# A change to a kernel

A Trainium2 kernel in raw Bass. Each change is traced through the code before it is run; then its result is given, and at the end why.

## The inputs

From the reference program:

~~~python
D_MODEL = 1024
BATCH = 1
SEQ = 512
DEPTH = 2
MIX_WIDTH = D_MODEL
CONV_WIDTH = MIX_WIDTH // 2
CONV_GROUPS = 8
CONV_K = 3
RET_HEADS = 4
RET_WIDTH = MIX_WIDTH - CONV_WIDTH
RET_HEAD_DIM = RET_WIDTH // RET_HEADS
CHUNK = 128
D_FF = 4 * D_MODEL
ROPE_BASE = 10000.0
EPS = 1e-6
N_MOD = 6
IN_SIZES = (CONV_WIDTH, CONV_WIDTH, CONV_WIDTH, RET_WIDTH, RET_WIDTH, RET_WIDTH, RET_WIDTH)
IN_COLS = sum(IN_SIZES)
IN_SPLITS = [int(s) for s in np.cumsum(IN_SIZES)[:-1]]
kernel_name = "hybrid_shortconv_retention_adaln_trunk"
_drawn_inputs = setup_inputs
def setup_inputs(seed: int = 0) -> dict:
    key = jax.random.key(seed)
    ks = jax.random.split(key, 14)
    f32 = jnp.float32
    x = jax.random.normal(ks[0], (BATCH, SEQ, D_MODEL), f32)
    c = jax.random.normal(ks[1], (BATCH, D_MODEL), f32)
    norm1_g = 1.0 + 0.05 * jax.random.normal(ks[2], (DEPTH, D_MODEL), f32)
    w_in = jax.random.normal(ks[3], (DEPTH, D_MODEL, IN_COLS), f32) * D_MODEL ** -0.5
    conv_w = jax.random.normal(ks[4], (DEPTH, CONV_K, CONV_WIDTH), f32) * CONV_K ** -0.5
    ret_norm_g = 1.0 + 0.05 * jax.random.normal(ks[5], (DEPTH, RET_WIDTH), f32)
    w_out = jax.random.normal(ks[6], (DEPTH, MIX_WIDTH, D_MODEL), f32) * MIX_WIDTH ** -0.5
    norm2_g = 1.0 + 0.05 * jax.random.normal(ks[7], (DEPTH, D_MODEL), f32)
    w_up = jax.random.normal(ks[8], (DEPTH, D_MODEL, D_FF), f32) * D_MODEL ** -0.5
    w_down = jax.random.normal(ks[9], (DEPTH, D_FF, D_MODEL), f32) * D_FF ** -0.5
    w_ada = jax.random.normal(ks[10], (DEPTH, D_MODEL, N_MOD * D_MODEL), f32) * (0.5 * D_MODEL ** -0.5)
    b_ada = 0.02 * jax.random.normal(ks[11], (DEPTH, N_MOD * D_MODEL), f32)
    final_g = 1.0 + 0.05 * jax.random.normal(ks[12], (D_MODEL,), f32)
    return {"x": x, "c": c, "norm1_g": norm1_g, "w_in": w_in, "conv_w": conv_w,
            "ret_norm_g": ret_norm_g, "w_out": w_out, "norm2_g": norm2_g,
            "w_up": w_up, "w_down": w_down, "w_ada": w_ada, "b_ada": b_ada,
            "final_g": final_g}
def setup_inputs(seed=0):
    import zlib
    import numpy as np
    out = dict(_drawn_inputs(seed))
    spreads = {}
    factors = {'ret_norm_g': 5.365}
    for name, (base, spread) in spreads.items():
        noise = np.random.default_rng([zlib.crc32(name.encode()), seed]).standard_normal(out[name].shape)
        drawn = base * np.exp(spread * noise) if base else spread * noise
        out[name] = __import__('jax').numpy.asarray(drawn.astype(out[name].dtype))
    for name, factor in factors.items():
        out[name] = (out[name] * factor).astype(out[name].dtype)
    return out
~~~

## The kernel

This version passes the check below. Parts that the changes do not touch are left out, as marked.

~~~python
from contextlib import ExitStack
import concourse.bass as bass
from concourse import mybir
P = 128
D = 1024
T = 512
DEPTH = 2
KT = D // P
HEADS = 4
EPS = 1e-6
SLOTS = 4
UNITS = 100
STEPS = UNITS // SLOTS
MODS = 6 * KT
TOKEN_TILES = T // P
HALVES = (slice(0, T // 2), slice(T // 2, T))
WHOLE = slice(0, T)
HALVES_D = (slice(0, D // 2), slice(D // 2, D))
SQ_MIX, SQ_MLP = 4 + 2 * 4, 2 * KT
SQ = SQ_MIX + SQ_MLP
# ... lines 21 to 32 stand in the diff
ED = ED_LAST + 2 * KT
XS_H, XS_Y, XS_H2, XS_U = 0, 16, 24, 40
XS = 72
C_G1, C_G2, C_CONV, C_RET = 0, 8, 16, 28
PARAMS = 32
M_GATE1, M_SH2, M_SC2, M_GATE2 = range(2 * KT, MODS, KT)
F32 = mybir.dt.float32
F32R = mybir.dt.float32r
# ... lines 41 to 43 left out
def trunk(nc, xT, c_cols, weights, ada, params, bias, final_g, identity, tables, outT):
    with ExitStack() as ctx:
# ... lines 46 to 92 left out
        h_hi = sb("h_hi", [P, KT, T], F32R)
        h_lo = sb("h_lo", [P, KT, T], F32R)
        w_raw = sb("w_raw", [P, SLOTS, D])
# ... lines 96 to 126 left out
        buf_a = sb("buf_a", [P, 2, T])
# ... lines 128 to 133 left out
        ps = ctx.enter_context(nc.psum_tensor("ps", [P, 8, T], F32))
# ... lines 135 to 141 left out
        S1, S2, S3, S4 = range(4)
        T1, T2, T3, T4 = range(4)
        C11, M7, C12, C21 = range(4)
        rinv = ps[:, RMS, :]
        c_row = ps[:, 6:8, :].rearrange("p a t -> p (a t)")
# ... lines 147 to 164 left out
        mod_added = sem("mod_added")
        evac_act = sem("evac_act")
# ... lines 167 to 174 left out
        pair_ps = sem("pair_ps")
        pair_copied = sem("pair_copied")
        c2_added = sem("c2_added")
        s_raw, s_hi_done, s_split = sem("s_raw"), sem("s_hi_done"), sem("s_split")
# ... lines 179 to 197 left out
        def _(sp):
            def load_weight(l, step, j):
                u = l * UNITS + step * SLOTS + (SLOTS + j)
                sp.wait_ge(w_lo_done, u + 1)
                sp.dma_start(w_raw[:, j, :], weights[bass.ds(below(u, DEPTH * UNITS), 1), :, :].rearrange("a p n -> p (a n)")
                             ).then_inc(w_in[j], 16)
            def load_ada(b, slot, since):
                sp.wait_ge(ada_done, b + (SLOTS - since + 1))
                sp.dma_start(ada_raw[:, slot, :],
                             ada[bass.ds(below(b + FIRST_MODS, DEPTH * MODS), 1), :, :].rearrange("a p n -> p (a n)")
                             ).then_inc(ada_in[slot], 16)
            def load_step(l, step, adas, b, since=SLOTS):
                for j in range(SLOTS):
                    load_weight(l, step, j)
                    for a in range(j * adas // SLOTS, (j + 1) * adas // SLOTS):
                        load_ada(b + a, a % since, since)
# ... lines 214 to 238 left out
            with sp.Fori(0, DEPTH) as l:
                b0 = l * MODS
                for j in range(SLOTS):
                    load_weight(l, 0, j)
                with sp.If(l < 1):
                    at = slice(HEADS * T, HEADS * T + 2 * T)
                    sp.dma_start(tab[:, at], tables[:, at]).then_inc(rope_in, 16)
                for j in range(SLOTS):
                    load_ada(b0 + j, j, SLOTS)
                at = slice(0, HEADS * T)
                sp.dma_start(tab[:, at], tables[:, at]).then_inc(decay_in, 16)
                load_step(l, 1, 4, b0 + 4)
                load_step(l, 2, 4, b0 + 8)
                with sp.Fori(0, HEADS) as i:
                    load_step(l, i + 3, 2, b0 + i * 2 + 12, since=2)
                for j in range(SLOTS):
                    load_weight(l, 7, j)
                    load_ada(b0 + (20 + j), j, 2 if j < 2 else SLOTS)
                for j in range(SLOTS):
                    load_ada(b0 + (24 + j), j, SLOTS)
                load_step(l, 8, 0, 0)
                for j in range(SLOTS):
                    load_ada(b0 + (28 + j), j, SLOTS)
                load_step(l, 9, 0, 0)
                load_step(l, 10, 0, 0)
                with sp.Fori(0, 3) as i:
                    for q in range(4):
                        def rows():
                            with sp.If(l < DEPTH - 1):
                                for a in range(2):
                                    load_ada(b0 + i * 6 + (32 + 2 * q + a), a, 2)
                        load_step(l, i * 4 + (11 + q), 0, 0)
                        if q < 2:
                            rows()
                        if q == 2:
                            with sp.If(i < 2):
                                rows()
                load_step(l, 23, 0, 0)
# ... lines 277 to 285 left out
        def _(pe):
# ... lines 287 to 292 left out
            def unit(u, j, bank, hi, lo, k0=0, first=True, last=True):
                pe.wait_ge(w_lo_done, u + (SLOTS + 1))
                for k in range(KT):
                    mm = three(bank, j, k, hi[:, k0 + k, :], lo[:, k0 + k, :], first and k == 0, last and k == KT - 1)
                mm.then_inc(pe_unit, 1)
# ... lines 298 to 323 left out
            def v_end(k0, tiles, xs=None):
                for units in ((0, 2), (2, 4)):
                    for k in range(k0, KT):
                        if xs is not None and units[0] == 0:
                            pe.wait_ge(xs_lo, xs + (k + 1))
# ... lines 329 to 333 left out
            def v_step(u, xs, n, added):
                for units in ((0, 2), (2, 4)):
                    for j in range(*units):
                        pe.wait_ge(w_lo_done, u + (j + SLOTS + 1))
                    for part in ([0, 1],) if units[0] == 0 else ([0], [1]):
                        for k in range(KT):
                            if units[0] == 0:
                                pe.wait_ge(xs_lo, xs + (k + 1))
# ... lines 342 to 350 left out
                for k in range(4):
                    pe.wait_ge(xs_lo, xs + (KT + k + 1))
# ... lines 353 to 387 left out
            def down(u, u_split, evac, group):
                pe.wait_ge(xs_lo, u_split)
                for j in (2, 3):
                    pe.wait_ge(w_lo_done, u + (j + SLOTS + 1))
                    if j == 2:
                        pe.wait_ge(evac_dve, evac)
                    for m in range(2):
                        for k in range(CHUNK):
                            mm = three(2 * j + m, j, CHUNK * m + k, u_hi[:, CHUNK * group + k, :],
                                       u_lo[:, CHUNK * group + k, :], k == 0, k == CHUNK - 1)
                    mm.then_inc(pe_unit, 1)
# ... lines 399 to 412 left out
            def pair(u, l, p, evac):
# ... lines 414 to 439 left out
                mixed(C12, s_hi[:, S1, :], s_lo[:, S1, :], T1).then_inc(pair_ps, 1)
                pe.wait_ge(w_lo_done, u + (SLOTS + 2))
                mixed(C21, w_hi[:, 1, T:2 * T], w_lo[:, 1, T:2 * T], T4).then_inc(pair_ps, 1)
                pe.wait_ge(s_split, l * (4 * PAIRS) + p * 4 + 4)
                pe.wait_ge(pair_copied, l * (4 * PAIRS) + p * 4 + 4)
                product(C12, s_hi[:, S4, :], s_lo[:, S4, :], lambda k: h_hi[:, 4 + k, HALVES[1]],
                        lambda k: h_lo[:, 4 + k, HALVES[1]]).then_inc(pe_unit, 2)
# ... lines 447 to 465 left out
            with pe.Fori(0, DEPTH) as l:
                u0, ea, ed, xs = l * UNITS, l * EA, l * ED, l * XS
                for j in range(2 * SLOTS):
                    if j in (2, 3):
                        pe.wait_ge(v_centered, l * TOKEN_TILES + j)
                    elif j >= SLOTS:
                        pe.wait_ge(evac_act, ea + (EA_QK + j - SLOTS + 1))
                    unit(u0 + (U_QK + j), j % SLOTS, QK_BANK[j % SLOTS], h_hi, h_lo)
                with pe.Fori(0, HEADS) as h:
                    uh = u0 + h * SLOTS + U_HEAD
                    pe.wait_ge(evac_act, ea + h * 2 + (EA_HEAD - 1))
# ... lines 477 to 493 left out
                    pe.wait_ge(evac_act, ea + h * 2 + EA_HEAD)
# ... lines 495 to 503 left out
                    pe.wait_ge(evac_dve, ed + h * 2 + 1)
# ... lines 505 to 508 left out
                    pe.wait_ge(evac_dve, ed + h * 2 + 2)
                    unit(uh + 3, 3, 3, h_hi, h_lo)
                for k0, k1 in ((0, 6), (6, KT)):
                    for j in range(SLOTS):
                        if k0 == 0:
                            pe.wait_ge(w_lo_done, u0 + (U_OUT + j + SLOTS + 1))
                        for k in range(k0, k1):
                            if j == 0:
                                pe.wait_ge(xs_lo, xs + (XS_Y + k + 1))
# ... lines 518 to 521 left out
                for half in range(2):
                    for j in range(SLOTS):
                        if half == 0:
                            pe.wait_ge(w_lo_done, u0 + (U_OUT + SLOTS + j + SLOTS + 1))
                        if half or j >= 2:
                            pe.wait_ge(evac_dve, ed + (2 + ED_OUT + (j + 3 if half else j - 1)))
                        unit_half(j, OUT_BANK[half][j], half, y_hi, y_lo)
                        if half and j == 0:
                            mean_squares(n, 0, added + (SQ_MIX - SLOTS))
# ... lines 531 to 545 stand in the diff
                pe.wait_ge(evac_act, ea + EA)
                pe.wait_ge(c2_added, l * (2 * PAIRS) + (2 * PAIRS + 4))
                pe.wait_ge(xs_lo, xs + (XS_U + 32))
                for half in range(2):
                    for j in range(SLOTS):
                        if half == 0:
                            pe.wait_ge(w_lo_done, u0 + (U_LAST + j + SLOTS + 1))
                        down_half(j, half, ed + (2 + ED_LAST))
                        if half and j == 0:
                            mean_squares(n, 0, added + KT)
                        if half and j == 1:
                            spread(n, 0, HALVES[0])
# ... lines 558 to 563 left out
        def _(act):
            def split_hi(l, step, j, cols=slice(0, D)):
                u = l * UNITS + step * SLOTS + (SLOTS + j)
                act.wait_ge(w_in[j], (l * STEPS + step) * 16 + 32)
                act.wait_ge(pe_unit, u + 1)
                nc.scalar.copy(w_hi[:, j, cols], w_raw[:, j, cols]).then_inc(w_hi_done, 1)
            def pe_has(l, u):
                act.wait_ge(pe_unit, l * UNITS + u + (SLOTS + 1))
# ... lines 572 to 586 left out
            def square(added, s, xk, at=WHOLE):
                act.wait_ge(ssum_added, added + s + 1)
                nc.scalar.activation(buf_a[:, s % 2, at], xk, ACT.Square).then_inc(sq_ready, 1)
# ... lines 590 to 617 left out
            for m in range(KT):
# ... lines 619 to 622 left out
                if m == 3:
                    for i in range(2):
                        act.wait_ge(c_ps, i + 1)
                        nc.scalar.copy(c_act[:, HALVES_D[i]], ps[:, 6 + i, :]).then_inc(c_ready, 1)
            def first_split(j):
                act.wait_ge(w_in[j], 16)
                nc.scalar.copy(w_hi[:, j, :], w_raw[:, j, :]).then_inc(w_hi_done, 1)
# ... lines 630 to 655 left out
            with act.Fori(0, DEPTH) as l:
                for j in range(SLOTS):
                    if j < 2:
                        act.wait_ge(w_in[j], l * (STEPS * 16) + 32)
                        act.wait_ge(pe_unit, l * U_LAST + (SLOTS + j + 1))
                        nc.scalar.copy(w_hi[:, j, :], w_raw[:, j, :]).then_inc(w_hi_done, 1)
                    else:
                        split_hi(l, 0, j)
                with act.If(l > 0):
                    act.wait_ge(evac_dve, l * ED + 2)
                    for i in range(2):
                        nc.scalar.copy(ps[:, 6 + i, :], c_act[:, HALVES_D[i]]).then_inc(c_ready, 1)
                for i in range(2):
                    for j in range(SLOTS):
# ... lines 670 to 674 left out
                        nc.scalar.copy(buf_a[:, j % 2, :], ps[:, bank, :]).then_inc(evac_act, 1)
# ... lines 676 to 678 left out
                with act.Fori(0, HEADS) as h:
# ... lines 680 to 682 left out
                    nc.scalar.copy(gr[:], ps[:, 0, :]).then_inc(evac_act, 1)
                    split_hi(l, h + 3, 0)
                    pe_has(l, h * 4 + (U_HEAD + 1))
                    nc.scalar.copy(cc, ps[:, 1, :]).then_inc(evac_act, 1)
# ... lines 687 to 689 left out
                    nc.scalar.activation(buf_a[:, 0, :], ps[:, O, :], ACT.Square).then_inc(osq_ready, 1)
                    act.wait_ge(osq_ready, n + 1)
                    nc.scalar.copy(osq_hi[:], buf_a[:, 0, :]).then_inc(osq_hi_done, 1)
                    split_hi(l, h + 3, 2)
                    act.wait_ge(var_ps, n + 1)
                    nc.scalar.activation(buf_a[:, 1, :], ps[:, STAT, :], ACT.Sqrt, bias=eps[:, 0:1]).then_inc(std_ready, 1)
# ... lines 696 to 698 left out
                    nc.scalar.copy(y_hi[:, bass.ds(h * 2, 1), :].rearrange("p a t -> p (a t)"), conv).then_inc(xs_hi, 1)
# ... lines 700 to 714 left out
                def relu(tile, bank, j):
                    pe_has(l, j)
                    nc.scalar.activation(buf_a[:, tile % 2, :], ps[:, bank, :], ACT.Relu).then_inc(evac_act, 1)
                def u_square(tile, base, evac):
                    act.wait_ge(evac_act, l * EA + evac)
                    act.wait_ge(xs_lo, l * XS + base + (XS_U + tile - 1))
                    nc.scalar.activation(buf_b[:, tile % 2, :], buf_a[:, tile % 2, :], ACT.Square).then_inc(rsq_ready, 1)
                def u_high(tile, base, slot):
                    act.wait_ge(rsq_ready, l * 32 + base + (tile + 1))
                    nc.scalar.copy(u_hi[:, slot, :], buf_b[:, tile % 2, :]).then_inc(xs_hi, 1)
                def t_high(t):
                    act.wait_ge(t_raw, l * 5 + 5)
                    nc.scalar.copy(t_hi[:, t, :, :], t_full[:, t, :, :]).then_inc(t_hi_done, 1)
                def s_high(p, at, index):
                    act.wait_ge(s_raw, l * (4 * PAIRS) + p * 4 + index)
                    nc.scalar.copy(s_hi[:, at, :], s_full[:, at, :]).then_inc(s_hi_done, 1)
                for j in range(SLOTS):
                    relu(j, j, U_UP + j)
# ... lines 733 to 795 stand in the diff
                        act.wait_ge(w_in[j], (l * STEPS + 24) * 16 + 32)
                        pe_has(l, U_LAST - 3)
                        nc.scalar.copy(v_hi[:, j, :], w_raw[:, j, :]).then_inc(w_hi_done, 1)
                added = l * SQ + SQ_MIX
                def down_square(half, m):
                    act.wait_ge(evac_dve, l * ED + (2 + ED_LAST + half * KT + m + 1))
                    square(added, half * KT + m, x[:, m, HALVES[half]], HALVES[half])
# ... lines 803 to 816 left out
        def _(dve):
            def split_lo(l, step, j, cols=slice(0, D)):
                dve.wait_ge(w_hi_done, l * UNITS + step * SLOTS + (SLOTS + j + 1))
                nc.vector.tensor_tensor(w_lo[:, j, cols], w_raw[:, j, cols], w_hi[:, j, cols].bitcast(F32), ALU.subtract
                                        ).then_inc(w_lo_done, 1)
            def pe_has(l, u):
                dve.wait_ge(pe_unit, l * UNITS + u + (SLOTS + 1))
            def reduce_ada(use, slot, j, pair, by=c_act[:]):
                dve.wait_ge(ada_in[slot], use * 16 + 16)
                if j == 0:
                    dve.wait_ge(mod_added, pair + KT)
                nc.vector.tensor_tensor_reduce(out=ada_raw[:, slot, :], in0=ada_raw[:, slot, :], in1=by,
                                               scale=1.0, scalar=0.0, op0=ALU.mult, op1=ALU.add,
                                               accum_out=ada_sum[:, j:j + 1]).then_inc(ada_done, 1)
            def add_bias(pair, col):
                dve.wait_ge(ada_done, pair * 2 + (SLOTS + 2))
                nc.vector.tensor_tensor(mod[:, bass.ds(col, 2)], ada_sum[:],
                                        bia[:, bass.ds(below(pair * 2 + FIRST_MODS, DEPTH * MODS, 2), 2)],
                                        ALU.add).then_inc(mod_added, 1)
            def early_ada(l, b):
                pair = l * (MODS // 2) + b // 2
                reduce_ada(l * (6 if b % SLOTS >= 2 else 18) + b // SLOTS, b % SLOTS, b % 2, pair, c_row)
                if b % 2:
                    add_bias(pair, FIRST_MODS + b - 1)
            def ada_pair(l, p, col, j, later=False):
                if isinstance(p, int) and p in (11, 13, 15):
                    reduce_ada(l * 6 + (p - 5) // 2, 2 + j, j, l * (MODS // 2) + p)
                elif isinstance(p, int) and p < 16:
                    reduce_ada(l * 18 + (p - 3 if p < 12 else 2 + p // 2), j, j, l * (MODS // 2) + p)
                else:
                    reduce_ada(l * 18 + p - (6 if later else 3), j, j, l * (MODS // 2) + p)
                if j:
                    add_bias(l * (MODS // 2) + p, col)
            def xs_low(l, i, out, full, hi):
                dve.wait_ge(xs_hi, l * XS + i + 1)
                nc.vector.tensor_tensor(out, full, hi.bitcast(F32), ALU.subtract).then_inc(xs_lo, 1)
            def norm_scale(n, half, tiles=2):
                t0 = half * 2 if tiles == 2 else 0
                dve.wait_ge(norm_std, n * 2 + half)
                nc.vector.reciprocal(rstd[:, t0:t0 + tiles], std[:, t0:t0 + tiles]).then_inc(norm_r, 1)
                dve.wait_ge(norm_r, n * 4 + (half * 2 - 1))
# ... lines 858 to 861 left out
            def norm_gain(n, which, scale, g):
                nc.vector.scalar_tensor_tensor(out=gm[:, which, :], in0=scale, scalar=1.0, in1=g,
                                               op0=ALU.add, op1=ALU.mult).then_inc(gm_ready, 1)
            def product(xs, n, which, half, k):
# ... lines 866 to 868 left out
                if k >= 4 and which == 0:
                    dve.wait_ge(xs_lo, xs + (half * KT + k - 3))
# ... lines 871 to 874 left out
            def low(xs, which, half, k):
                shift = 2 * k if which == 0 else M_SH2 + k
                at = HALVES[half]
                dve.wait_ge(xs_hi, xs + (half * KT + k + 1))
                nc.vector.scalar_tensor_tensor(out=h_lo[:, k, at],
                                               in0=xr_all[:, k, at] if which else ring[k % 4][:, at],
                                               scalar=mod[:, shift:shift + 1], in1=h_hi[:, k, at].bitcast(F32),
                                               op0=ALU.add, op1=ALU.subtract).then_inc(xs_lo, 1)
            def between(l, step, xs, n, which, rest):
# ... lines 884 to 900 left out
                dve.wait_ge(w_lo_done, l * UNITS + (step * SLOTS + 2 * SLOTS + 2))
# ... lines 902 to 905 left out
            def final(half):
                at = HALVES[half]
                dve.wait_ge(fin_in, 16)
                dve.wait_ge(rinv_ps, 4 * DEPTH + half)
# ... lines 910 to 918 left out
            def center_v(l, i, t):
# ... lines 920 to 925 left out
                nc.vector.tensor_reduce(vsum[:], vp, AX_X, ALU.add).then_inc(v_summed, 1)
                dve.wait_ge(v_summed, l * TOKEN_TILES + (i + 1))
                nc.vector.scalar_tensor_tensor(
                    out=v_tok[:, :, t * P:(t + 1) * P], in0=vsum[:].unsqueeze(2).to_broadcast([P, HEADS, P]),
                    scalar=-1.0 / P, in1=vp, op0=ALU.mult, op1=ALU.add).then_inc(v_centered, 1)
            def residual(m, bank, gate_col, at=WHOLE):
                xm = x[:, bass.ds(m, 1), at].rearrange("p a t -> p (a t)")
                nc.vector.scalar_tensor_tensor(out=xm, in0=ps[:, bank, at], scalar=mod[:, bass.ds(m + gate_col, 1)],
                                               in1=xm, op0=ALU.mult, op1=ALU.add).then_inc(evac_dve, 1)
# ... lines 935 to 937 left out
            dve.sem_inc(mod_added, KT)
            dve.sem_inc(c2_added, 4)
# ... lines 940 to 1015 left out
            with dve.Fori(0, DEPTH) as l:
# ... lines 1017 to 1034 left out
                with dve.Fori(0, HEADS) as h:
# ... lines 1036 to 1053 left out
                    dve.wait_ge(evac_act, l * EA + h * 2 + (EA_HEAD + 2))
# ... lines 1055 to 1061 left out
                    for t in (1, 2):
                        dve.wait_ge(conv_step, n * 3 + (t + 1))
                        nc.vector.scalar_tensor_tensor(out=conv, in0=z[:, t:t + T], scalar=tap[t], in1=conv,
                                                       op0=ALU.mult, op1=ALU.add).then_inc(conv_step, 1)
# ... lines 1066 to 1070 left out
                    nc.vector.scalar_tensor_tensor(out=egr[:], in0=egr[:], scalar=1.0, in1=buf_a[:, 1, :],
                                                   op0=ALU.add, op1=ALU.mult).then_inc(gate_step, 1)
# ... lines 1073 to 1086 left out
                    split_lo(l, h + 3, 3)
                for j in range(SLOTS):
                    ada_pair(l, 10 + j // 2, FIRST_MODS + 20 + j // 2 * 2, j % 2)
                dve.wait_ge(mod_added, l * 24 + 12)
                for j in range(SLOTS):
                    pe_has(l, U_OUT + j)
                    residual(j, j, M_GATE1)
                    split_lo(l, 7, j)
                    ada_pair(l, 12 + j // 2, M_GATE2 + j // 2 * 2, j % 2, later=True)
                def out_rest(j):
                    pe_has(l, U_OUT + SLOTS + j)
                    residual(SLOTS + j, OUT_BANK[1][j], M_GATE1, HALVES[1])
                for j in range(SLOTS):
                    dve.wait_ge(pe_half, l * 16 + j + 1)
                    residual(SLOTS + j, OUT_BANK[0][j], M_GATE1, HALVES[0])
                dve.wait_ge(mod_added, l * 24 + 20)
                norm_gain(l * 2 + 1, 1, mod[:, M_SC2:M_SC2 + KT], par[:, bass.ds(l * PARAMS + C_G2, KT)])
                between(l, 8, l * XS + XS_H2, l * 2 + 1, 1, out_rest)
                def u_low(tile, base, slot):
                    xs_low(l, base + (XS_U + tile), u_lo[:, slot, :], buf_b[:, tile % 2, :], u_hi[:, slot, :])
                sh_low, sh_high = mod[:, M_SH2:M_SH2 + 4], mod[:, M_SH2 + 4:M_SH2 + KT]
                def t_of(t, k):
                    return t_full[:, t, k, :]
                def t_first():
                    nc.vector.tensor_tensor(sh_step[:], sh_high, sh_low, ALU.subtract).then_inc(t_raw, 1)
                    dve.wait_ge(xr_ready, l * 32 + 24)
                    nc.vector.tensor_tensor(t_full[:, T1, :, :], xr_all[:, 0:4, HALVES[1]],
                                            xr_all[:, 0:4, HALVES[0]], ALU.subtract).then_inc(t_raw, 1)
# ... lines 1115 to 1128 left out
                def t_low(t, index):
                    dve.wait_ge(t_hi_done, l * 4 + index)
                    nc.vector.tensor_tensor(t_lo[:, t, :, :], t_full[:, t, :, :], t_hi[:, t, :, :].bitcast(F32), ALU.subtract
                                            ).then_inc(t_split, 1)
# ... lines 1133 to 1136 left out
                def s_low(p, at, index):
                    dve.wait_ge(s_hi_done, l * (4 * PAIRS) + p * 4 + index)
                    nc.vector.tensor_tensor(s_lo[:, at, :], s_full[:, at, :], s_hi[:, at, :].bitcast(F32), ALU.subtract
                                            ).then_inc(s_split, 1)
                def raw_loaded(step):
                    for j in range(2):
                        dve.wait_ge(w_in[j], (l * STEPS + step) * 16 + 32)
                def s_seen(p, count):
                    dve.wait_ge(s_raw, l * (4 * PAIRS) + p * 4 + count)
                def s3_sum():
                    s_sum(S3, block_of(0, 0), block_of(1, 0), ALU.subtract)
                def s1_sum():
                    s_sum(S1, block_of(1, 0), block_of(1, 1), ALU.add)
                def s2_sum(p):
                    s_seen(p, 2)
                    s_sum(S2, s_full[:, S1, :], block_of(0, 0), ALU.subtract)
                def s4_sum(p):
                    s_seen(p, 3)
                    s_sum(S4, block_of(0, 1), s_full[:, S2, :], ALU.subtract)
                def residuals(u, group):
                    for m in range(4):
                        if m % 2 == 0:
                            pe_has(l, u + (2 + m // 2))
                        residual(4 * group + m, 4 + m, M_GATE2)
                def gate_pair(pair_at, col):
                    for j in range(2):
                        ada_pair(l, pair_at, col, j, later=True)
                t_first()
                split_lo(l, 9, 0)
                split_lo(l, 9, 1)
                u_low(0, 0, 0)
                u_low(1, 0, 1)
                split_lo(l, 9, 2)
                u_low(2, 0, 2)
# ... lines 1171 to 1258 stand in the diff
                              par[:, bass.ds(below(l * PARAMS + PARAMS + C_G1, DEPTH * PARAMS, KT), KT)])
                residuals(U_LAST - 4, 1)
                split_lo(l, 23, 3)
                with dve.If(l < DEPTH - 1):
                    for j in range(2):
                        dve.wait_ge(w_hi_done, l * UNITS + (25 * SLOTS + j + 1))
                        nc.vector.tensor_tensor(v_lo[:, j, :], w_raw[:, j, :], v_hi[:, j, :].bitcast(F32), ALU.subtract
# ... lines 1266 to 1288 left out
        def _(pool):
            def clear_sum(n):
                pool.wait_ge(rinv_ps, n * 2 - 1)
                zero = z[:, 0:1].to_broadcast([P, T])
                nc.gpsimd.tensor_tensor(ssum[:], zero, zero, ALU.add).then_inc(ssum_clear, 1)
            def add_square(n, added, s, slot, at=WHOLE):
# ... lines 1295 to 1297 left out
                nc.gpsimd.tensor_tensor(ssum[:, at], ssum[:, at], buf_a[:, slot, at], ALU.add).then_inc(ssum_added, 1)
            def split_lo(l, step, j):
                pool.wait_ge(w_hi_done, l * UNITS + step * SLOTS + (SLOTS + j + 1))
                nc.gpsimd.tensor_tensor(w_lo[:, j, :], w_raw[:, j, :], w_hi[:, j, :].bitcast(F32), ALU.subtract
                                        ).then_inc(w_lo_done, 1)
# ... lines 1303 to 1319 left out
            with pool.Fori(0, DEPTH) as l:
                def current(h, n, roped):
# ... lines 1322 to 1327 left out
                    nc.gpsimd.tensor_tensor(v_cur[:], v_tok[:, bass.ds(h, 1), :].rearrange("p a t -> p (a t)"),
                                            zero, ALU.add).then_inc(cur_ready, 1)
                for j in range(2 * SLOTS):
                    a, b = buf_a[:, j % 2, :], buf_b[:, j % 2, :]
                    pool.wait_ge(evac_act, l * EA + (EA_QK + j + 1))
# ... lines 1333 to 1335 left out
                    nc.gpsimd.tensor_tensor(qkT[:, j, :], a, b, ALU.add).then_inc(rope_done, 1)
# ... lines 1337 to 1368 left out
def weight_stream(w_in, w_out, w_up, w_down):
    import numpy as np
    units = []
    for l in range(DEPTH):
# ... lines 1373 to 1381 left out
        up, down = columns(w_up[l]), columns(w_down[l])
# ... lines 1383 to 1423 left out
~~~

## The check

Each version is built for the chip and then run in the instruction-level simulator with its race detector on. The run must end, and the outputs must be finite and agree with the reference within bounds. A version can fail by a data race, a semaphore race, a deadlock, NaN or inf, wrong values, a read of memory that it has not written, or a refusal by the build. The simulator fills memory that was never written with NaN and refuses most reads of bytes that still belong to an earlier tile. The race detector takes semaphore waits and drains, with what follows from them, as order. Queue order serves between TensorE's matmuls and transposes, except in the row-tile case below; on another engine it does not order a compute instruction's write after an earlier compute instruction's read, whatever the distance. It also counts as data races, when nothing orders them, two engines on one PSUM bank and 32-partition quadrant, reads included; two matmuls from different row tiles of one tiling mode into one bank and quadrant; and two Pool instructions in which different Q7 cores both read or both write the same 16 partitions, the cores being counted from each operand's start partition. A wait on an engine's compute instruction covers its earlier compute instructions. Most reads of SBUF or PSUM bytes last written under another tensor's name are refused, padding included.

## Change 1, to the kernel above

~~~diff
--- before.py
+++ after.py
@@ -21,12 +21,12 @@
 FIRST_MODS = 2 * KT
 CHUNK = 4
 CHUNKS = 4 * KT // CHUNK
-PAIRS = 12
+PAIRS = 13
 EARLY, ADAS = 12, MODS
 U_V, U_QK, U_HEAD, U_OUT = 0, 4, 12, 28
 U_UP = 36
 U_PLAIN, U_PAIR, U_LAST = 40, 48, 96
-EA_QK, EA_HEAD, EA_UP, EA_PAIR = 0, 8, 16, 24
+EA_QK, EA_HEAD, EA_UP, EA_PAIR = 0, 8, 16, 22
 EA = EA_PAIR + 3 * PAIRS
 ED_HEAD, ED_OUT, ED_DOWN = 0, 8, 20
 ED_LAST = ED_DOWN + 7 * KT
@@ -531,15 +531,16 @@
                         if half and j == 1:
                             spread(n, 0, HALVES[0])
                 first_step(u0 + U_UP, xs + XS_H2, n, added + SQ_MIX)
-                for i in range(2):
-                    for j in range(2):
-                        pe.wait_ge(evac_act, ea + (EA_UP + 2 * i + j + 1))
-                        unit(u0 + (U_PLAIN + 4 * i + j), j, 2 * i + j, h_hi, h_lo)
-                    down(u0 + (U_PLAIN + 4 * i), xs + (XS_U + CHUNK), ed + (2 + ED_DOWN + 4 * i), 0)
+                for j in range(2):
+                    pe.wait_ge(evac_act, ea + (EA_UP + j + 1))
+                    unit(u0 + (U_PLAIN + j), j, j, h_hi, h_lo)
+                down(u0 + U_PLAIN, xs + (XS_U + CHUNK), ed + (2 + ED_DOWN), 0)
+                pair(u0 + (U_PLAIN + 4), l, 0, ea + EA_PAIR)
+                down(u0 + (U_PLAIN + 4), xs + (XS_U + CHUNK), ed + (2 + ED_DOWN + 4), 0)
                 with pe.Fori(0, 3) as i:
                     for q in range(4):
                         u = u0 + i * 16 + (U_PAIR + 4 * q)
-                        pair(u, l, i * 4 + q, ea + i * 12 + (EA_PAIR + 3 * q))
+                        pair(u, l, i * 4 + (q + 1), ea + i * 12 + (EA_PAIR + 3 * q + 3))
                         down(u, xs + i * 8 + (XS_U + 8 + 4 * (q // 2)), ed + i * 16 + (2 + ED_DOWN + 8 + 4 * q),
                              1 - q // 2)
                 n, added = l * 2 + 2, l * SQ + SQ_MIX
@@ -733,63 +734,62 @@
                     split_hi(l, 9, j)
                     u_square(j, 0, EA_UP + j + 1)
                     u_high(j, 0, j)
-                for i in range(2):
-                    for j in range(2):
-                        tile = 4 + 2 * i + j
-                        relu(tile, 2 * i + j, U_PLAIN + 4 * i + j)
-                        split_hi(l, 10 + i, j, slice(T, D) if i and j else slice(0, D))
-                        u_square(tile, 0, EA_UP + tile + 1)
-                        t_high((T3, T2, T1, T4)[2 * i + j])
-                        u_high(tile, 0, tile)
-                    if i == 0:
-                        split_hi(l, 10, 2)
-                        split_hi(l, 10, 3)
+                for j in range(2):
+                    relu(4 + j, j, U_PLAIN + j)
+                    split_hi(l, 10, j, slice(T, D) if j else slice(0, D))
+                    u_square(4 + j, 0, EA_UP + 4 + j + 1)
+                    t_high((T3, T1)[j])
+                    u_high(4 + j, 0, 4 + j)
+                    t_high((T2, T4)[j])
+                for index, at in enumerate((S3, S1, S2, S4)):
+                    s_high(0, at, index + 1)
+                split_hi(l, 10, 2)
+                def pair_step(i, q):
+                    p, step = i * 4 + q, i * 4 + (10 + q)
+                    evac = i * 12 + (EA_PAIR + 3 * q)
+                    tile = 2 * q + 6
+                    def pair_has(count):
+                        act.wait_ge(pair_ps, l * (6 * PAIRS) + i * 24 + (6 * q + count))
+                    pair_has(1)
+                    nc.scalar.copy(ps[:, C12, HALVES[0]], ps[:, C11, HALVES[0]]).then_inc(pair_copied, 1)
+                    pair_has(2)
+                    nc.scalar.copy(buf_a[:, 1, HALVES[0]], ps[:, M7, HALVES[0]]).then_inc(pair_copied, 1)
+                    pair_has(3)
+                    nc.scalar.copy(ps[:, C21, HALVES[0]], ps[:, C12, HALVES[0]]).then_inc(pair_copied, 1)
+                    pair_has(4)
+                    nc.scalar.activation(buf_a[:, 0, HALVES[0]], ps[:, C11, HALVES[0]], ACT.Relu).then_inc(evac_act, 1)
+                    pair_has(5)
+                    nc.scalar.copy(buf_a[:, 1, HALVES[1]], ps[:, C12, HALVES[0]]).then_inc(pair_copied, 1)
+                    split_hi(l, step, 3)
+                    def next_high(*which):
+                        for at, index in which:
+                            s_high(p + 1, at, index)
+                    if q < 4:
+                        next_high((S3, 1), (S1, 2), (S2, 3))
                     else:
-                        for index, at in enumerate((S3, S1, S2, S4)):
-                            s_high(0, at, index + 1)
-                        split_hi(l, 11, 2)
+                        with act.If(i < 2):
+                            next_high((S3, 1), (S1, 2), (S2, 3))
+                    pe_has(l, i * 16 + (U_PAIR + 4 * q - 3))
+                    nc.scalar.activation(buf_a[:, 0, HALVES[1]], ps[:, C12, HALVES[0]], ACT.Relu
+                                         ).then_inc(evac_act, 1)
+                    split_hi(l, step + 1, 0)
+                    u_square(tile, i * 8, evac + 2)
+                    act.wait_ge(c2_added, l * (2 * PAIRS) + i * 8 + (2 * q + 6))
+                    nc.scalar.activation(buf_a[:, 1, :], buf_a[:, 1, :], ACT.Relu).then_inc(evac_act, 1)
+                    split_hi(l, step + 1, 1, slice(T, D) if q < 4 else slice(0, D))
+                    u_high(tile, i * 8, tile % 8)
+                    u_square(tile + 1, i * 8, evac + 3)
+                    if q < 4:
+                        next_high((S4, 4))
+                    else:
+                        with act.If(i < 2):
+                            next_high((S4, 4))
+                    u_high(tile + 1, i * 8, tile % 8 + 1)
+                    split_hi(l, step + 1, 2)
+                pair_step(0, 0)
                 with act.Fori(0, 3) as i:
-                    for q in range(4):
-                        p, step = i * 4 + q, i * 4 + (11 + q)
-                        evac = i * 12 + (EA_PAIR + 3 * q)
-                        def pair_has(count):
-                            act.wait_ge(pair_ps, l * (6 * PAIRS) + i * 24 + (6 * q + count))
-                        pair_has(1)
-                        nc.scalar.copy(ps[:, C12, HALVES[0]], ps[:, C11, HALVES[0]]).then_inc(pair_copied, 1)
-                        pair_has(2)
-                        nc.scalar.copy(buf_a[:, 1, HALVES[0]], ps[:, M7, HALVES[0]]).then_inc(pair_copied, 1)
-                        pair_has(3)
-                        nc.scalar.copy(ps[:, C21, HALVES[0]], ps[:, C12, HALVES[0]]).then_inc(pair_copied, 1)
-                        pair_has(4)
-                        nc.scalar.activation(buf_a[:, 0, HALVES[0]], ps[:, C11, HALVES[0]], ACT.Relu).then_inc(evac_act, 1)
-                        pair_has(5)
-                        nc.scalar.copy(buf_a[:, 1, HALVES[1]], ps[:, C12, HALVES[0]]).then_inc(pair_copied, 1)
-                        split_hi(l, step, 3)
-                        def next_high(*which):
-                            for at, index in which:
-                                s_high(p + 1, at, index)
-                        if q < 3:
-                            next_high((S3, 1), (S1, 2), (S2, 3))
-                        else:
-                            with act.If(i < 2):
-                                next_high((S3, 1), (S1, 2), (S2, 3))
-                        pe_has(l, i * 16 + (U_PAIR + 4 * q + 1))
-                        nc.scalar.activation(buf_a[:, 0, HALVES[1]], ps[:, C12, HALVES[0]], ACT.Relu
-                                             ).then_inc(evac_act, 1)
-                        split_hi(l, step + 1, 0)
-                        u_square(2 * q, i * 8 + 8, evac + 2)
-                        act.wait_ge(c2_added, l * (2 * PAIRS) + i * 8 + (2 * q + 6))
-                        nc.scalar.activation(buf_a[:, 1, :], buf_a[:, 1, :], ACT.Relu).then_inc(evac_act, 1)
-                        split_hi(l, step + 1, 1, slice(T, D) if q < 3 else slice(0, D))
-                        u_high(2 * q, i * 8 + 8, 2 * q)
-                        u_square(2 * q + 1, i * 8 + 8, evac + 3)
-                        if q < 3:
-                            next_high((S4, 4))
-                        else:
-                            with act.If(i < 2):
-                                next_high((S4, 4))
-                        u_high(2 * q + 1, i * 8 + 8, 2 * q + 1)
-                        split_hi(l, step + 1, 2)
+                    for q in range(1, 5):
+                        pair_step(i, q)
                 split_hi(l, 23, 3)
                 with act.If(l < DEPTH - 1):
                     for j in range(2):
@@ -1171,88 +1171,87 @@
                 split_lo(l, 9, 3)
                 u_low(3, 0, 3)
                 t_second()
-                gate_pair(14, M_GATE2 + 4)
                 split_lo(l, 10, 0)
                 u_low(4, 0, 4)
                 t_low(T3, 1)
-                split_lo(l, 10, 1)
-                u_low(5, 0, 5)
-                t_low(T2, 2)
-                gate_pair(15, M_GATE2 + 6)
-                dve.wait_ge(mod_added, l * 24 + 24)
-                split_lo(l, 10, 2)
-                split_lo(l, 10, 3)
-                residuals(U_PLAIN, 0)
-                raw_loaded(11)
+                raw_loaded(10)
                 s3_sum()
                 s1_sum()
                 s2_sum(0)
                 s4_sum(0)
-                split_lo(l, 11, 0)
-                u_low(6, 0, 6)
+                t_low(T2, 2)
+                split_lo(l, 10, 1, slice(T, D))
+                u_low(5, 0, 5)
                 t_low(T1, 3)
-                split_lo(l, 11, 1, slice(T, D))
-                u_low(7, 0, 7)
                 t_low(T4, 4)
                 for index, at in enumerate((S3, S1, S2, S4)):
                     s_low(0, at, index + 1)
-                split_lo(l, 11, 2)
-                with dve.Fori(0, 3) as i:
-                    for q in range(4):
-                        p, step = i * 4 + q, i * 4 + (11 + q)
-                        def pair_has(count):
-                            dve.wait_ge(pair_ps, l * (6 * PAIRS) + i * 24 + (6 * q + count))
-                        residuals(i * 16 + (U_PAIR - 4 + 4 * q), 1 - q % 2)
-                        split_lo(l, step, 3)
-                        def next_rows():
-                            with dve.If(l < DEPTH - 1):
-                                gate_pair(i * 3 + (16 + q), i * 6 + 2 * q)
-                        if q < 2:
+                split_lo(l, 10, 2)
+                def pair_step(i, q):
+                    p, step = i * 4 + q, i * 4 + (10 + q)
+                    tile = 2 * q + 6
+                    def pair_has(count):
+                        dve.wait_ge(pair_ps, l * (6 * PAIRS) + i * 24 + (6 * q + count))
+                    if q == 1:
+                        dve.wait_ge(mod_added, l * 24 + 24)
+                    residuals(i * 16 + (U_PAIR - 8 + 4 * q), q % 2)
+                    split_lo(l, step, 3)
+                    def next_rows():
+                        with dve.If(l < DEPTH - 1):
+                            gate_pair(i * 3 + (15 + q), i * 6 + 2 * q - 2)
+                    if q == 0:
+                        gate_pair(14, M_GATE2 + 4)
+                        gate_pair(15, M_GATE2 + 6)
+                    if q in (1, 2):
+                        next_rows()
+                    if q == 3:
+                        with dve.If(i < 2):
                             next_rows()
-                        if q == 2:
-                            with dve.If(i < 2):
-                                next_rows()
-                        def next_early():
-                            raw_loaded(step + 1)
-                            pair_has(2)
-                            s3_sum()
-                            pair_has(5)
-                            s1_sum()
-                            s2_sum(p + 1)
-                        def next_late():
-                            pe_has(l, i * 16 + (U_PAIR + 4 * q + 1))
-                            s4_sum(p + 1)
-                        def next_low():
-                            for index, at in enumerate((S3, S1, S2)):
-                                s_low(p + 1, at, index + 1)
-                        if q < 3:
+                    def next_early():
+                        raw_loaded(step + 1)
+                        pair_has(2)
+                        s3_sum()
+                        pair_has(5)
+                        s1_sum()
+                        s2_sum(p + 1)
+                    def next_late():
+                        pe_has(l, i * 16 + (U_PAIR + 4 * q - 3))
+                        s4_sum(p + 1)
+                    def next_low():
+                        for index, at in enumerate((S3, S1, S2)):
+                            s_low(p + 1, at, index + 1)
+                    if q < 4:
+                        next_early()
+                    else:
+                        with dve.If(i < 2):
                             next_early()
-                        else:
-                            with dve.If(i < 2):
-                                next_early()
-                        pair_has(6)
-                        dve.wait_ge(pair_copied, l * (4 * PAIRS) + i * 16 + (4 * q + 4))
-                        nc.vector.tensor_tensor(buf_a[:, 1, HALVES[0]], buf_a[:, 1, HALVES[0]], ps[:, C21, HALVES[0]],
-                                                ALU.add).then_inc(c2_added, 1)
-                        nc.vector.tensor_tensor(buf_a[:, 1, HALVES[1]], buf_a[:, 1, HALVES[1]], ps[:, M7, HALVES[0]],
-                                                ALU.add).then_inc(c2_added, 1)
-                        if q < 3:
+                    pair_has(6)
+                    dve.wait_ge(pair_copied, l * (4 * PAIRS) + i * 16 + (4 * q + 4))
+                    nc.vector.tensor_tensor(buf_a[:, 1, HALVES[0]], buf_a[:, 1, HALVES[0]], ps[:, C21, HALVES[0]],
+                                            ALU.add).then_inc(c2_added, 1)
+                    nc.vector.tensor_tensor(buf_a[:, 1, HALVES[1]], buf_a[:, 1, HALVES[1]], ps[:, M7, HALVES[0]],
+                                            ALU.add).then_inc(c2_added, 1)
+                    if q < 4:
+                        next_late()
+                        next_low()
+                    else:
+                        with dve.If(i < 2):
                             next_late()
                             next_low()
-                        else:
-                            with dve.If(i < 2):
-                                next_late()
-                                next_low()
-                        split_lo(l, step + 1, 0)
-                        u_low(2 * q, i * 8 + 8, 2 * q)
-                        split_lo(l, step + 1, 1, slice(T, D) if q < 3 else slice(0, D))
-                        u_low(2 * q + 1, i * 8 + 8, 2 * q + 1)
-                        if q < 3:
+                    split_lo(l, step + 1, 0)
+                    u_low(tile, i * 8, tile % 8)
+                    split_lo(l, step + 1, 1, slice(T, D) if q < 4 else slice(0, D))
+                    u_low(tile + 1, i * 8, tile % 8 + 1)
+                    if q < 4:
+                        s_low(p + 1, S4, 4)
+                    else:
+                        with dve.If(i < 2):
                             s_low(p + 1, S4, 4)
-                        else:
-                            with dve.If(i < 2):
-                                s_low(p + 1, S4, 4)
-                        split_lo(l, step + 1, 2)
+                    split_lo(l, step + 1, 2)
+                pair_step(0, 0)
+                with dve.Fori(0, 3) as i:
+                    for q in range(1, 5):
+                        pair_step(i, q)
                 with dve.If(l < DEPTH - 1):
                     dve.wait_ge(mod_added, l * 24 + 32)
                     norm_gain(l * 2 + 2, 0, mod[:, 1:2 * KT:2],
~~~

### Trace

1. The diff, hunk by hunk.
   - Constants: `PAIRS` 12 to 13, `EA_PAIR` 24 to 22, so `EA` goes from 60 to 61.
   - PE: the second plain round (units 44 to 47) becomes `pair(..., l, 0, ea + EA_PAIR)` plus a `down`. Loop pairs become 1 to 12. Banks 0 to 7; `pair_ps`, `pe_unit`, `evac_act`.
   - ACT: tiles 6 and 7 leave the relu loop, `t_high` calls are regrouped, and `pair_step` is a function called once with (0, 0) and then for q = 1..4. Touches `w_hi`, `s_hi`, `t_hi`, `buf_a`, `u_hi`.
   - DVE: gate pairs 14 and 15 move into `pair_step(0, 0)`; `raw_loaded(10)` and the S sums move ahead of `split_lo(l, 10, 1, ...)`; the pair body is a function. Touches `w_raw`, `w_lo`, `s_full`, `t_lo`, `mod`.

2. Step and unit numbering. `load_weight` uses `u = l * UNITS + step * SLOTS + (SLOTS + j)`, so step 10 holds units 44 to 47 and step 11 holds 48 to 51. PE needs `w_lo_done >= u + 5` for unit u, so splitting unit u brings the count to u + 5. ACT's `split_hi` waits for `pe_unit >= u + 1`, which is unit u - 4 finished. New pair 0 is `u0 + (U_PLAIN + 4)` = unit 44, hence step 10. The old first pair, unit 48, was step 11.

3. `evac_act`. `EA_UP` = 16; tiles 0 to 3 give 17 to 20, tiles 4 and 5 give 21 and 22. Each pair adds three: one from the first Relu, one from the C12 Relu and one from the whole-row Relu. Pair 0 starts at 22, pair 1 at 25 (`EA_PAIR + 3 * q + 3`, q = 0), pair 12 at 22 + 24 + 12 = 58. The end is 61 = `EA`. Counts agree.

4. `pair_ps` and `pair_copied`. ACT and DVE use `i * 24 + 6 * q + count`; p = 4i + q gives 6p. At p = 0 it is 0, at i = 1, q = 2 it is 36, at i = 2, q = 4 it is 72, and 72 + 6 = 78 = 6 * 13. `pair_copied` takes four increments per pair, 52 per layer; `c2_added` two, 26. ACT's wait at p is `i * 8 + 2q + 6` = 2p + 6, which with the initial 4 means both additions. PE's final wait 26 + 4 also fits.

5. Down and residual order. `residuals(i * 16 + (U_PAIR - 8 + 4 * q), q % 2)` gives unit 40 group 0, 44 group 1, 48 group 0, ..., 88 group 0 at i = 2, q = 4; the trailing call takes 92 group 1. PE's downs are 40, 44, 48, ..., 92. Banks 4 to 7 are released by `ed + 2 + ED_DOWN`, then + 4, four residuals each. These match.

6. Is `mod` at `M_GATE2` ready in `pair_step(0, 0)`, now that the wait for `l * 24 + 24` sits at q = 1? The first residuals read columns M_GATE2 to M_GATE2 + 3, written by gate pairs 12 and 13. The last explicit wait was `l * 24 + 20`, covering only the pairs up to 11. However, `t_low` waits on `t_hi_done`, ACT raised it after `t_raw >= l * 5 + 5`, and DVE raised `t_raw` after those `add_bias` instructions. A wait on an engine's compute instruction covers its earlier compute instructions, so this read is ordered. The other four columns are covered by the q = 1 wait: 8 + 16 = 24 is pair 15 done.

7. Order of T splits. ACT's loop gives j = 0: T3, T2; j = 1: T1, T4. DVE waits `t_low(T3, 1)`, `t_low(T2, 2)`, `t_low(T1, 3)`, `t_low(T4, 4)`. Same order, so each count names the right block.

8. Ada rows. SP loads rows 28 to 31 before step 9, after pairs 12 and 13 are reduced. Its row 32 load waits `ada_done >= b0 + 35`, row 30 reduced, which is `gate_pair(15)` in `pair_step(0, 0)`. That DVE work needs step 10 slot 3, loaded earlier by `load_step(l, 10, 0, 0)`. Row 32's pair uses index i * 3 + 15 + q = 16 at q = 1, and column 0. No cycle appears.

9. Who may overwrite `w_raw` while DVE forms the S sums of pair 0? The new DVE sequence is:
   `split_lo(l, 10, 0)`, `u_low(4, 0, 4)`, `t_low(T3, 1)`, `raw_loaded(10)`, `s3_sum()`, `s1_sum()`, `s2_sum(0)`, `s4_sum(0)`, `t_low(T2, 2)`, then `split_lo(l, 10, 1, slice(T, D))`.
   In layer 0, `split_lo(l, 10, 0)` is unit 44 and raises `w_lo_done` to 49. SP, past `load_step(l, 10, 0, 0)`, enters the Fori with `load_step(l, 11, ...)`: `load_weight(l, 11, 0)` has u = 48 and waits `sp.wait_ge(w_lo_done, u + 1)` = 49. That is its only wait before `sp.dma_start(w_raw[:, 0, :], ...)` with unit 48.
   SP really can be there: step 10's slots 2 and 3 waited for 47 and 48, met by `split_lo(l, 9, 2)` and `split_lo(l, 9, 3)`, both earlier on DVE.

10. Do the sums read slot 0? `s3_sum` takes `block_of(0, 0)` and `block_of(1, 0)`; `s4_sum` takes `block_of(0, 1)`. The definition of `block_of` is left out, but `raw_loaded` guards the sums with `w_in[0]` and `w_in[1]`, the DMA counters of `w_raw` slots 0 and 1, and the blocks cover two units by two K halves. Whichever index is the slot, (0, 0) lies in slot 0.
    Could anything hold the DMA until after the sums? SP waits on neither `s_raw` nor any later DVE count before this load. The increment to 49 belongs to an instruction issued before the sums, so the wait covers only what precedes it. The DMA write of unit 48 and the DVE reads of unit 44 are unordered, in both layers.

11. The same point in the loop. In `pair_step`, `next_early` and `next_late` run all four sums on step + 1 and only then comes `split_lo(l, step + 1, 0)`. At p = 0 that is sums on step 11, then the split to 53, which lets SP load step 12. That order is safe; so was the old prelude, with the sums of step 11 before `split_lo(l, 11, 0)`. Only the new prelude has the release before the reads. Slot 1 is safe, since `split_lo(l, 10, 1, ...)` follows the sums.

12. Is the extra `w_in[0]` wait in `raw_loaded(10)` a semaphore race? Its value (l * 25 + 10) * 16 + 32 was already awaited by ACT in `split_hi(l, 10, 0)`, and DVE followed that through `w_hi_done`. The step 11 increments can overlap the wait but are not needed for it. It is weaker than step 9.

13. Weighing. The counters of evacuations, pairs, residuals, gates and T blocks all close, and no deadlock shows. The one fault holds on every schedule: the DMA that refills `w_raw` slot 0 is released at `w_lo_done` 49 while the S sums of pair 0 still have to read that slot. Wrong S values could follow from the same cause, but the race detector should report the unordered accesses first. The forecast is a data race on `w_raw` slot 0.

Verdict before the run: it fails with a data race (chance of passing: 4 in 100).

### Result

The version failed with a data race.

~~~text
RaceCondition: Single-core race (core 0)
READ(w_raw) without proper synchronization with prior op WRITE(w_raw) that updates w_in0 to 208, but this READ only waited on w_in0 >= 192. The prior op is SDMA packets on HWDGE queue of SP (qSPDynamicHW) engines 0,1,2,3,4,5,6,7,8,9,10,11,12,13,14,15 (#105 on engine 0).
Prior Instruction I-668 :  SP DMACopy out=[dt.float32@w_raw_set:[[4096, 128], [1, 1024]], R64[SP_bcreg0_lo:SP_bcreg0_hi]] in=[dt.float32@weights_set:R[SP_tmp_666][[1024, 128], [1, 1024]], R64[SP_bcreg0_lo:SP_bcreg0_hi]] queue=qSPDynamicHW mode=Copy oob_is_err=True cce_op=AluOpType.bypass single_packet=False ant_dge_precooked=True  update:S[w_in0]+=16
Current Instruction I-6429 : DVE TensorTensor wait:S[w_in1]>=R[DVE_tmp_6425] out=[dt.float32@s_full_74_set+1024:[[2048, 128], [1, 512]]] in=[dt.float32@w_raw_set:[[4096, 128], [1, 512]], dt.float32@w_raw_set+1024:[[4096, 128], [1, 512]]] op=AluOpType.subtract  update:S[s_raw]++1
~~~

## Trying a fix

Steps 9 and 10 found this: I-668 is SP's `w_raw` refill raising `w_in0` to 208, while I-6429, a DVE subtract into `s_full`, waited only for 192. The release `split_lo(l, 10, 0)` must follow all four sums; the loop already has that order.

~~~diff
--- before.py
+++ after.py
@@ -1172,5 +1172,4 @@
                 u_low(3, 0, 3)
                 t_second()
-                split_lo(l, 10, 0)
                 u_low(4, 0, 4)
                 t_low(T3, 1)
@@ -1180,4 +1179,5 @@
                 s2_sum(0)
                 s4_sum(0)
+                split_lo(l, 10, 0)
                 t_low(T2, 2)
                 split_lo(l, 10, 1, slice(T, D))
~~~

The increment to 49 now comes from a DVE instruction after the sums, so the wait of SP covers their reads of slot 0. `u_low(4, 0, 4)` and `t_low(T3, 1)` need only ACT work that waits for unit 40 and the step 10 load, so no cycle appears. The order of `w_lo_done` stays 49, then 50. The remaining risk is a second fault in left-out lines of `pair` or `s_sum`, which the first race may have hidden. Chance of passing: 82 in 100.

The patched version read memory that it had not written, or went out of bounds.

~~~text
RuntimeError: Attempt to read data for sbuf tensor ada_raw (id: 36) accessed memory that's potentially conflicting with
  - s_hi_72 (line 100, 
~~~

### A second try, on top of the first

The race on `w_raw` is no longer reported; another fault shows. The message, cut after `s_hi_72 (line 100, `, refuses a read of `ada_raw` whose bytes were last written as `s_hi`. In `ada_pair`, p = 15 reads slots 2 and 3; the loop's rows use only slots 0 and 1, so `s_hi` likely lies over 2 and 3. Change 1 moved `gate_pair(15, ...)` into `pair_step(0, 0)`, behind the sums that let ACT run `s_high(0, ...)`, and DVE's own `s_low(0, ...)` even waits for those writes. Rows 30 and 31 must therefore be reduced before `s3_sum()`, as before the change. Pair 14 goes first, since `reduce_ada` waits for `pair + KT`. The wait for `l * 24 + 24` goes with them: same-engine reads of `ada_raw` are then finished before any sum writes.

~~~diff
--- before.py
+++ after.py
@@ -1174,4 +1174,7 @@
                 u_low(4, 0, 4)
                 t_low(T3, 1)
+                gate_pair(14, M_GATE2 + 4)
+                gate_pair(15, M_GATE2 + 6)
+                dve.wait_ge(mod_added, l * 24 + 24)
                 raw_loaded(10)
                 s3_sum()
@@ -1193,6 +1196,4 @@
                     def pair_has(count):
                         dve.wait_ge(pair_ps, l * (6 * PAIRS) + i * 24 + (6 * q + count))
-                    if q == 1:
-                        dve.wait_ge(mod_added, l * 24 + 24)
                     residuals(i * 16 + (U_PAIR - 8 + 4 * q), q % 2)
                     split_lo(l, step, 3)
@@ -1200,7 +1201,4 @@
                         with dve.If(l < DEPTH - 1):
                             gate_pair(i * 3 + (15 + q), i * 6 + 2 * q - 2)
-                    if q == 0:
-                        gate_pair(14, M_GATE2 + 4)
-                        gate_pair(15, M_GATE2 + 6)
                     if q in (1, 2):
                         next_rows()
~~~

Both pairs are reduced before the first `s_raw` increment, so ACT's `s_high` and DVE's `s_low` follow the last reads of slots 2 and 3. SP loads rows 28 to 31 before step 9, whose splits DVE has already passed, so no cycle appears. `mod_added` still reaches 24 before any residual reads the gates. The risk lies in the left-out placements and in `pair`, where another overlap or a stale wait may still hide. Chance of passing: 80 in 100.

The patched version passed the check.

The run confirms that both reported faults are gone; the patched version was not run on a chip. Slots 2 and 3 lying under `s_hi` was an inference from left-out lines, and the pass does not prove the exact slots. The patch cures both faults. It gives up the move of `gate_pair(14, ...)` and `gate_pair(15, ...)` into `pair_step(0, 0)`. The moved `mod_added` wait was not tested alone.

## Why change 1 failed

The rule of the first fault comes from the code and the check: a wait on an engine's compute instruction covers its earlier compute instructions, not its later ones. Before the change, the sums of step 11 stood before `split_lo(l, 11, 0)`, so the count that released slot 0 to the DMA covered their reads.

The rule of the second fault comes from the check: most reads of bytes last written under another tensor's name are refused. Tensors that share memory need every read of a byte's old contents before the new write of that byte, or in the instruction that makes it. Before the change, `gate_pair(15, M_GATE2 + 6)` stood before the sums, and `s_high` waits for their `s_raw`.

A chip is exposed to the first fault too. The Trainium skill's page on DMA says that DMA engines do not wait on semaphores: a wait is made on the issuing sequencer before the DMA is dispatched. Here the wait of SP for 49 does not cover the reads. The sums could take unit 48's bytes; whether they do depends on timing, and no chip was run. If `s_hi` lies over slots 2 and 3 of `ada_raw`, a chip meets the second fault as well, whatever the timing: `s_low(0, ...)` waits for all four `s_high` writes before `pair_step(0, 0)` reduces pair 15.

The trace in hindsight. Step 9 decided the race: slot 0 of `w_raw` is released at `w_lo_done` 49, before the sums. Step 10 rested on the left-out `block_of` and argued around it. The printed operands settle it: the first index is the slot, since (1, 0) lies at +1024. Step 12's doubt about the added wait on `w_in[0]` did not become the report; the patched version keeps `raw_loaded(10)`. Step 13 counted one fault, and the runs showed two. Step 8 followed the counts of the ada rows but not the memory under `ada_raw`, where moving pair 15 behind the sums and `s_high` broke the order. The placements are left out, so the printed lines show only that the order had changed, not that the two tensors share bytes.

To carry over. When readers of a staging buffer are moved relative to the instruction whose semaphore lets a DMA refill it, compute the refill's wait value, and check that every reader of that slot is an earlier compute instruction of the engine whose compute instruction makes the increment that reaches it, or is waited for by that engine before that instruction or by the refill's issuer. When a reader is moved later, check also which tensors may share its bytes, and that it still comes before their first write of those bytes.
